# A change to a kernel

A Trainium2 kernel in raw Bass. Each change is traced through the code before it is run; then its result is given, and at the end why.

## The inputs

From the reference program:

~~~python
D_MODEL = 1024
BATCH = 1
SEQ = 256
DEPTH = 1
N_META = 16
BLK = 128
META_BLK = BLK
MLA_HEADS = 6
MLA_Q_RANK = 256
MLA_KV_RANK = 128
MLA_NOPE = 64
MLA_ROPE = 32
MLA_V = 64
ROPE_THETA = 10000.0
DIFF_HEADS = 4
DIFF_QK = 32
DIFF_V = 2 * DIFF_QK
SWA_HEADS = 6
SWA_KV_HEADS = 2
SWA_HD = 64
WINDOW = 128
REL_BUCKETS = 32
REL_MAX_DIST = 128
N_BIAS_HEADS = DIFF_HEADS + SWA_HEADS
D_FF = -(-(8 * D_MODEL) // (3 * 256)) * 256
NEG_INF = -1e30
IN_WIDTHS = (MLA_Q_RANK, MLA_KV_RANK, MLA_ROPE,
             DIFF_HEADS * 2 * DIFF_QK, DIFF_HEADS * 2 * DIFF_QK, DIFF_HEADS * DIFF_V,
             SWA_HEADS * SWA_HD, SWA_KV_HEADS * SWA_HD, SWA_KV_HEADS * SWA_HD)
D_IN = sum(IN_WIDTHS)
IN_OFFSETS = tuple(sum(IN_WIDTHS[:i + 1]) for i in range(len(IN_WIDTHS) - 1))
D_MIX = MLA_HEADS * MLA_V + DIFF_HEADS * DIFF_V + SWA_HEADS * SWA_HD
DN_HEADS = 8
DN_HEAD_DIM = 128
DN_W = DN_HEADS * DN_HEAD_DIM
DN_CONV = 4
DN_CHUNK = 64
NSA_HEADS = 16
NSA_GROUPS = 4
def setup_inputs(seed=0):
    out = dict(first_inputs(seed))
    for name, value in second_inputs(seed + 1).items():
        if name != "x":
            out[name + "_2"] = value
    return out
def setup_inputs(seed=0):
    import zlib
    import numpy as np
    out = dict(_drawn_inputs(seed))
    spreads = {}
    factors = {'attn_norm': 3.239,
     'mla_q_norm': 8.0,
     'mla_kv_norm': 8.0,
     'diff_lambda': 4.817,
     'diff_subln': 5.139,
     'swa_sinks': 22.869,
     'ffn_norm': 3.308,
     'norm_mix_2': 4.436,
     'dn_out_norm_2': 8.0,
     'nsa_q_norm_2': 8.0,
     'nsa_k_norm_cmp_2': 200.0,
     'nsa_k_norm_slc_2': 81.737,
     'nsa_k_norm_win_2': 92.607,
     'cmp_pos_k_2': 8.0,
     'cmp_pos_v_2': 29.24,
     'norm_mlp_2': 12.533}
    for name, (base, spread) in spreads.items():
        noise = np.random.default_rng([zlib.crc32(name.encode()), seed]).standard_normal(out[name].shape)
        drawn = base * np.exp(spread * noise) if base else spread * noise
        out[name] = __import__('jax').numpy.asarray(drawn.astype(out[name].dtype))
    for name, factor in factors.items():
        out[name] = (out[name] * factor).astype(out[name].dtype)
    return out
~~~

## The kernel

This version passes the check below. Parts that the changes do not touch are left out, as marked.

~~~python
import math
from contextlib import ExitStack
import numpy as np
import concourse.bass as bass
from concourse import mybir
F32 = mybir.dt.float32
I32 = mybir.dt.int32
F32R = mybir.dt.float32r
ALU = mybir.AluOpType
ACT = mybir.ActivationFunctionType
AXX = mybir.AxisListType.X
P = 128
# ... lines 13 to 23 left out
BUCKETS, BH = 32, 10
# ... lines 25 to 36 left out
HB = P // 2
# ... lines 38 to 117 left out
def build(nc, consts, params, weights, x, meta, out, line_dram):
    ctx = ExitStack()
    with ctx:
# ... lines 121 to 191 left out
        gates_nsa = [half.rearrange("p (t n) -> p t n", t=TT) for half in (dn["DT"][:, 1024:2048], nsa["cv"][:, 4096:5120])]
# ... lines 193 to 215 left out
            i, n = job_piece[name], 0
            while i < len(PIECES) and n < AHEAD:
                n += PIECES[i].split(".")[0] != "cmp"
                i += 1
            return min(i, at_most.get(name, i))
        def full(eng, name):
            if eng in keep_ahead:
                keep_ahead[eng](beyond(name))
            b, n = jobs[name]
            eng.wait_ge(bank_full[b], n + 1)
        def freed(eng, name):
            if eng in keep_ahead:
                keep_ahead[eng](beyond(name))
            b, n = jobs[name]
            eng.wait_ge(bank_free[b], n + 1)
        def release(ins, name):
            ins.then_inc(bank_free[jobs[name][0]], 1)
        counts = {}
        def signal(ins, name, by=1):
            ins.then_inc(sem(name), by)
            counts[name] = counts.get(name, 0) + by
            return counts[name]
        piece_used = {}
        def used_up(eng, name):
            after = piece_used[name]
            if isinstance(after, tuple):
                eng.wait_ge(sem(after[0]), after[1])
            else:
                b, n = jobs[after]
                eng.wait_ge(bank_full[b], n + 1)
        def loaded(eng, name):
            i = INDEX[name]
            eng.wait_ge(sem(f"piece_in{i % RAW}"), 16 * (i // RAW + 1))
            return raw[:, i % RAW, 0:WIDTHS[name]]
        def split_slot(name):
            if name in APART:
                apart = arena_r[:, apart_at[APART.index(name)]:][:, 0:2 * PIECE]
                return apart[:, 0:PIECE], apart[:, PIECE:2 * PIECE]
            j = PART[name] % SPLIT
            return parts[:, j, 0, 0:WIDTHS[name]], parts[:, j, 1, 0:WIDTHS[name]]
        def slot_free(eng, name):
            if name not in APART and PART[name] >= SPLIT:
                used_up(eng, RING[PART[name] - SPLIT])
        def groups_one():
            got = []
            for qt in range(TT):
                keys = META + P * (qt + 1)
                for name, hs in [("dif", range(0, 2)), ("dif", range(2, 4)), ("swa", range(0, 3)), ("swa", range(3, 6)),
                                 ("mla", range(0, 4)), ("mla", range(4, 6))]:
                    got.append(dict(kind=name, qt=qt, hs=list(hs), keys=keys, meta=META, tiles=qt + 1,
                                    name=f"{name}{qt}_{hs[0]}"))
            return sorted(got, key=lambda g: ("dif", "swa", "mla").index(g["kind"]))
        def groups_two():
            got = []
            for qt in range(TT):
                for g in (0, 2, 4, 6):
                    hs = [g + a + 8 * b for a in range(2) for b in range(2)]
                    got.append(dict(kind="cmp", qt=qt, hs=hs, keys=NC, meta=NC, tiles=0, name=f"cmp{qt}_{g}"))
                    for kind in ("slc", "win"):
                        got.append(dict(kind=kind, qt=qt, hs=hs, keys=P * (qt + 1), meta=0, tiles=qt + 1,
                                        name=f"{kind}{qt}_{g}"))
# ... lines 277 to 285 stand in the diff
            if i == len(G1):
                n_maps = 0
            g["maps"] = [(h, c) for h in g["hs"] for c in range(2)] if g["kind"] == "dif" else [(h, 0) for h in g["hs"]]
            g["first"] = n_maps
            n_maps += len(g["maps"])
            g["last"] = n_maps
            g["span"] = WIDE if g["kind"] == "cmp" else g["keys"]
            g["per"] = 1 if g["kind"] == "dif" else min(len(g["maps"]), 512 // g["span"])
            if i >= len(G1):
                g["per"] = 2
        for G in (G1, G2):
            for i, g in enumerate(G):
                g["i"] = i
                g["difs"] = sum(q["kind"] == "dif" for q in G[:i + 1])
                g["swas"] = sum(q["kind"] == "swa" for q in G[:i + 1])
        def backwards(ps):
            src = ps[:, 0:SEQ]
            return bass.AP(tensor=src.tensor, offset=src.offset + P - 1, ap=[src.ap[0], [P, TT], [-1, P]])
        def score_job(g, n):
            no, at = (n % 2, n // 2) if g["kind"] in ("cmp", "slc", "win") else (n // g["per"], n % g["per"])
            return f"qk_{g['name']}_{no}", g["span"] * at, at == 0, at == g["per"] - 1 or n == len(g["maps"]) - 1
        def heads_v(g, h):
            if g["kind"] in ("mla", "dif", "swa"):
                V = one["V"].rearrange("p (t n) -> p t n", t=3)
                off = {"mla": 64 * h, "dif": 384 + 64 * h, "swa": 640}[g["kind"]]
                return [V[:, 1 + t, off:off + WIDE] for t in range(2)], V[:, 0, off:off + WIDE]
            off = VVAT + {"slc": 0, "win": 256}[g["kind"]] + 64 * (h // 4)
            return [arena[:, off + 512 * t:off + 512 * t + WIDE] for t in range(TT)], None
        def heads_out(g):
            nm, h = len(g["hs"]), g["hs"][0]
            if g["kind"] == "cmp":
                return bank_of("pv_" + g["name"])[:, 0:64 * nm].rearrange("p (h d) -> p h d", h=nm)
            lead = 64 * (h // 3) if g["kind"] == "swa" else 0
            return bank_of("pv_" + g["name"])[:, 0:WIDE * nm].rearrange("p (h d) -> p h d", h=nm)[:, :, lead:lead + 64]
        def heads_qk(g, h, c):
            qs = slice(P * g["qt"], P * g["qt"] + P)
            ks = slice(0, g["keys"])
            if g["kind"] == "mla":
                return (one["qT"].rearrange("p (h n) -> p h n", h=MH)[0:96, h, qs],
                        one["kT"].rearrange("p (h n) -> p h n", h=MH)[0:96, h, ks])
            if g["kind"] == "dif":
                r = 32 * ((2 * h + c) % 4)
                return (one["dqT"].rearrange("p (h n) -> p h n", h=2)[r:r + 32, h // 2, qs],
                        one["dkT"].rearrange("p (h n) -> p h n", h=2)[r:r + 32, h // 2, ks])
            if g["kind"] == "swa":
                r = 64 * (h // 3)
                return (one["sQT"].rearrange("p (h n) -> p h n", h=3)[r:r + 64, h % 3, qs], one["sKT"][r:r + 64, ks])
            r = 64 * (h // 8)
            q = nsa["qT"].rearrange("p (h n) -> p h n", h=KD)[r:r + 64, h % 8, qs]
            if g["kind"] == "cmp":
                return q, kcT[r:r + 64, (h // 4) % 2, :]
            slot = {"slc": 0, "win": 2}[g["kind"]] + (h // 4) % 2
            return q, nsa["KT"].rearrange("p (h n) -> p h n", h=4)[r:r + 64, slot, ks]
        def map_bias(g, h):
            if g["kind"] == "mla":
                return cst("causal")[:, P * (1 - g["qt"]):ALL]
            if g["kind"] == "dif":
                return one["dz"].rearrange("p (h n) -> p h n", h=DH)[:, h, P * (1 - g["qt"]):ALL]
            if g["kind"] == "swa":
                return one["sz0" if g["qt"] == 0 else "sz1"].rearrange("p (h n) -> p h n", h=SH)[:, h, :]
            if g["kind"] == "cmp":
# ... lines 347 to 385 left out
        def _(pe):
# ... lines 387 to 429 left out
            def feature_product(name, cols, ps, acts=hT, ahead_of={}):
                w = [half.rearrange("p (k n) -> p k n", k=KD) for half in split(name)]
# ... lines 432 to 438 left out
            def token_products(unit, tiles, acts, width=512, amid=None, again=False):
                for job, cols in tiles:
                    opened(job)
                for j in range(4):
                    name = f"{unit}.{j}"
                    w = [half.rearrange("p (k n) -> p k n", k=2) for half in split(name)]
# ... lines 445 to 570 left out
            def features(*whats):
                for what in whats:
                    name = "p1_" + what
                    ps = opened(name)
                    cols = real if what[:2] in ("dq", "sq") else every
                    w = ALL if cols is every else SEQ
                    closed(feature_product("in1_" + what, cols, ps[:, 0:w]), name)
                    piece_used["in1_" + what] = name
# ... lines 579 to 698 left out
            def down(what, f0, nf, tag, tiles, acts, ready, before_last=None):
                def halves(f, t):
                    w = split(f"{what}.{f}")
# ... lines 702 to 710 left out
                if f0 + nf == tiles:
                    for t in range(TT):
                        for f in range(f0, f0 + nf):
# ... lines 714 to 720 left out
                            if f == tiles - 1:
                                piece_used[f"{what}.{f}"] = f"{tag}_1_1"
                            else:
                                done_with(f"{what}.{f}", last)
                    return
                ready(f0, nf)
                for f in range(f0, f0 + nf):
                    for t in range(TT):
                        last = halves(f, t)
                    done_with(f"{what}.{f}", last)
# ... lines 731 to 792 left out
            def conv_half(which, place, first, n):
                feature_pair(f"d{which}{first // 4}", n, f"cv_{which}{first // 2 + n}")
# ... lines 795 to 816 left out
                    r = slice(64 * s, 64 * s + 60)
                    ps = opened(f"hidT_{s}")
                    closed(nc.tensor.transpose(ps[:, 0:60], hidT[r, :], ident[r, r]), f"hidT_{s}")
            def compressed_keys_values():
                freed(pe, "hidT_0")
                freed(pe, "hidT_1")
                ps = opened("kvc2")
                for s in range(2):
                    for g in range(NSG):
                        slot = g if s else 2 * (g % 2) + g // 2
                        last = mm(ps[0:NC, 256 * s + 64 * slot:256 * s + 64 * slot + 64], hid[:, s, 15 * g:15 * g + 15],
                                  par("w2k" if s == 0 else "w2v"), start=True, stop=True)
                closed(last, "kvc2")
            def compressed_keys_turned():
                ps = opened("kcT")
                pe.wait_ge(sem("kc_norm"), 1)
                for s in range(2):
                    last = nc.tensor.transpose(ps[:, 16 * s:16 * s + NC], kcn[0:NC, P * s:P * s + P], ident[0:NC, 0:NC])
                closed(last, "kcT")
            def queries_turned():
                pe.wait_ge(sem("nq_norm"), 2)
                for k in range(KD):
                    name = f"nqT_{k}"
                    ps = opened(name)
                    for t in range(TT):
                        last = nc.tensor.transpose(ps[:, P * t:P * t + P], Q[:, t, P * k:P * k + P], ident)
                    closed(last, name)
            def keys_turned():
                pe.wait_ge(sem("nk_norm"), 2)
                for b in range(2):
                    name = f"nkT_{b}"
                    ps = opened(name)
                    for s in range(2):
                        for t in range(TT):
                            src = ksw[:, t, 256 * b + P * s:256 * b + P * s + P]
                            at = SEQ * s + P * t
                            last = nc.tensor.transpose(ps[:, at:at + P], src, ident)
                    closed(last, name)
            limit[0] = "small.0"
            token_products("qnsa0", [("nq0_0", tiles2[0])], hT, again=True)
            limit[0] = None
            small_products(0)
            limit[0] = "small.0"
            tile_turned(1)
            limit[0] = None
            token_products("qnsa0", [("nq0_1", tiles2[1])], hT)
            small_products(1)
            feature_pair("kvc", 0, "kvc_0")
            limit[0] = "qnsa1.2"
            feature_pair("kvc", 1, "kvc_1")
            limit[0] = None
            conv_half("k", 0, 0, 0)
            limit[0] = "qnsa1.3"
            compressed_hidden()
            limit[0] = None
            two_tokens("qnsa1", "nq1", amid={0: compressed_hidden_turned, 1: compressed_keys_values})
            conv_half("k", 0, 0, 1)
            compressed_keys_turned()
            two_tokens("ksw", "nk")
            queries_turned()
            conv_half("k", 0, 4, 0)
# ... lines 878 to 885 stand in the diff
            freed(pe, "nkT_0")
            freed(pe, "nkT_1")
            freed(pe, "nv_0")
            freed(pe, "nv_1")
            pe.wait_ge(sem("alibi"), 16)
            def decay_sums():
                pe.wait_ge(sem("gates"), 1)
                ps = opened("gc")
                for t in range(TT):
                    mm(ps[:, 8 * t:8 * t + 8], cst("upper"), gl[:, t, :], start=True, stop=True)
                closed(mm(ps[:, 16:24], ones[:, :], gl[:, 0, :], start=True, stop=True), "gc")
            def decay_rows(t, q):
                name = f"gr_{t}_{q}"
                ps = opened(name)
                for n in range(GH):
                    last = mm(ps[:, P * n:P * n + P], gl[:, t, GH * q + n:GH * q + n + 1].to_broadcast([P, P]),
# ... lines 902 to 908 stand in the diff
            cv = dnp["cv"].rearrange("p (w h n) -> p w h n", w=3, h=NH2)
            def cv_turn(w, tag):
                for t in range(TT):
                    for q in range(2):
                        name = f"{tag}_{t}_{q}"
                        ps = opened(name)
                        for n in range(GH):
                            last = nc.tensor.transpose(ps[:, P * n:P * n + P], cv[:, w, GH * q + n, P * t:P * t + P], ident)
                        closed(last, name)
            pe.wait_ge(sem("conv_done"), 8)
            cv_turn(0, "kt")
            z_half(0)
            pe.wait_ge(sem("conv_done"), 16)
            cv_turn(1, "vt2")
            pe.wait_ge(sem("conv_done"), 24)
            cv_turn(2, "qt2")
            Kt = dn["Kt"].rearrange("p (t h n) -> p t h n", t=TT, h=NH2)
            for t, q in pairs:
                c = slice(P * t, P * t + P)
                for what in ("qk", "kk"):
                    name = f"{what}_{t}_{q}"
                    ps = opened(name)
                    for n in range(GH):
                        h = GH * q + n
                        last = mm(ps[:, P * n:P * n + P], cv[:, 0, h, c], cv[:, 2 if what == "qk" else 0, h, c],
                                  start=True, stop=True)
                    closed(last, name)
            z_half(1)
            Xc, Yc, Mc = (dn[n].rearrange("p (g h n) -> p g h n", g=4, h=GH) for n in ("Xc", "Yc", "Mc"))
            LT = dn["LT"].rearrange("p (g h n) -> p g h n", g=4, h=GH)
            Yf = dn["Yi"].rearrange("p (g h n) -> p g h n", g=4, h=GH)
            half = [slice(0, HB), slice(HB, P)]
            def block_products(tag, pair, lhs, rhs, blocks=(0, 1)):
                ps = [opened(f"{tag}_{g}") for g in pair]
                last = [None, None]
                for turn_ in range(2):
                    for h in range(GH):
                        for n, g in enumerate(pair):
                            b = turn_ ^ n
                            if b in blocks:
                                last[n] = mm(ps[n][half[b], HB * h:HB * h + HB], lhs(g, h, b), rhs(g, h, b),
                                             start=True, stop=True)
                for n, g in enumerate(pair):
                    closed(last[n], f"{tag}_{g}")
            def lt_block(g, h, b):
                return LT[half[b], g, h, half[b]]
            limit[0] = "gn0.0"
            couples = [(0, 1), (2, 3)]
            for pair in couples:
                pe.wait_ge(sem("y_new"), pair[1] + 1)
                block_products("m0", pair, lt_block, lambda g, h, b: ident[half[b], half[b]])
            for lv in range(1, LEVELS - 1):
                for pair in couples:
                    for g in pair:
                        freed(pe, f"m0_{g}" if lv == 1 else f"x{lv - 1}_{g}")
                    block_products(f"m{lv}", pair, lt_block, lambda g, h, b: Xc[half[b], g, h, :])
                for pair in couples:
                    for g in pair:
                        freed(pe, f"m{lv}_{g}")
                        if lv > 1:
                            freed(pe, f"y{lv - 1}_{g}")
                    block_products(f"x{lv}", pair, lambda g, h, b: Yc[half[b], g, h, :], lambda g, h, b: Mc[half[b], g, h, :],
                                   (0, 1) if lv < LEVELS - 2 else (0,))
                    block_products(f"y{lv}", pair, lambda g, h, b: Mc[half[b], g, h, :], lambda g, h, b: Yc[half[b], g, h, :])
            limit[0] = None
            up, low = half
# ... lines 975 to 1076 left out
        def _(act):
# ... lines 1078 to 1182 left out
            def queries(dst, what, c, scale):
                full(act, f"p1_{what}{c}")
                release(A(dst[:, c, :].rearrange("p (t n) -> p t n", t=TT), backwards(bank_of(f"p1_{what}{c}")), ACT.Copy,
                          scale=scale), f"p1_{what}{c}")
# ... lines 1187 to 1278 left out
            tile_sums(0)
            tile_out(0)
            first_parts(INDEX["small.0"] + 1)
            tile_sums(1)
            first_parts(INDEX["kvc.2"] + 1)
            tile_out(1)
            def small_exponents():
                act.wait_ge(sem("small_in"), 1)
                signal(A(sig[:, :], sig[:, :], ACT.Exp, scale=-1.0), "small_exp")
                signal(A(soft[:, 16:32], soft[:, 16:32], ACT.Exp, scale=-1.0), "small_exp")
                signal(A(soft[:, 48:56], par("a_log"), ACT.Exp), "small_exp")
                act.wait_ge(sem("small_exp"), 3)
                signal(A(soft[:, 16:32], soft[:, 16:32], ACT.Ln, bias=1.0), "small_ln")
            Q = nsa["Q"].rearrange("p (t n) -> p t n", t=TT)
            ksw = nsa["ksw"].rearrange("p (t n) -> p t n", t=TT)
            VV = nsa["VV"].rearrange("p (t n) -> p t n", t=TT)
            cv = dnp["cv"].rearrange("p (w h n) -> p w h n", w=3, h=NH2)
            def conv_pieces(w, first, half):
                first_parts(beyond(f"cv_{'kvq'[w]}{first // 2 + half}"))
            def silu_conv(w, first, half):
                conv_pieces(w, first, half)
                h = first + 2 * half
                act.wait_ge(sem("conv_raw"), 8 * w + h + 2)
                signal(A(cv[:, w, h:h + 2, :], cv[:, w, h:h + 2, :], ACT.Silu), "conv_done", 2)
            def z_out(n):
                Z = dn["Z"].rearrange("p (t n) -> p t n", t=TT)
                for t in range(TT):
                    name = f"z{n}_{t}"
                    full(act, name)
                    release(A(Z[:, t, 512 * n:512 * n + 512], bank_of(name), ACT.Silu), name)
            def queries_out(n):
                for t in range(TT):
                    name = f"nq{n}_{t}"
                    full(act, name)
                    signal(A(q_sq[:, D * t + 512 * n:D * t + 512 * n + 512], bank_of(name), ACT.Square), "q_squares")
                    release(A(Q[:, t, 512 * n:512 * n + 512], bank_of(name), ACT.Copy), name)
            queries_out(0)
            for s in range(2):
                r = slice(64 * s, 64 * s + 60)
                full(act, f"hid_{s}")
                release(A(hidT[r, :], bank_of(f"hid_{s}")[r, 0:P], ACT.Gelu_apprx_tanh), f"hid_{s}")
            for s in range(2):
                full(act, f"hidT_{s}")
                release(A(hid[:, s, :], bank_of(f"hidT_{s}")[:, 0:60], ACT.Copy), f"hidT_{s}")
            queries_out(1)
            small_exponents()
            full(act, "kcT")
            act.wait_ge(sem("kc_zero"), 1)
            release(A(kcT[:, :, 0:NC],
                      bank_of("kcT")[:, 0:32].rearrange("p (s n) -> p s n", s=2)[:, :, 0:NC], ACT.Copy, scale=par("k_cmp")), "kcT")
            for t in range(TT):
                full(act, f"nk_{t}")
                signal(A(nsa["Z"][:, 512 * t:512 * t + 512], bank_of(f"nk_{t}"), ACT.Square), "k_squares")
                release(A(ksw[:, t, :], bank_of(f"nk_{t}"), ACT.Copy), f"nk_{t}")
            turned_out(lambda k: f"nqT_{k}", nsa["qT"].rearrange("p (k n) -> p k n", k=KD), SEQ, lambda k: par("nsa_q"),
                       parted=False)
            for t in range(TT):
                full(act, f"nv_{t}")
                release(A(VV[:, t, :], bank_of(f"nv_{t}"), ACT.Copy), f"nv_{t}")
            KT = nsa["KT"].rearrange("p (h n) -> p h n", h=4)
            for b in range(2):
# ... lines 1340 to 1347 stand in the diff
                signal(A(gcb[:, 32:40], gcb[:, 8:16], ACT.Exp), "gc_exp")
                signal(A(gcb[:, 40:48], gcb[:, 24:32], ACT.Exp), "gc_exp")
# ... lines 1350 to 1359 stand in the diff
                for q in range(2):
                    name = f"kt_{t}_{q}"
                    full(act, name)
                    sqb = dn["LT"].rearrange("p (g n) -> p g n", g=4)[:, 2 * t + q, :]
                    ins = A(sqb, bank_of(name), ACT.Square)
                    if t == 0:
# ... lines 1366 to 1372 stand in the diff
            first_parts(INDEX["gn0.1"] + 1)
            for t in range(TT):
                for q in range(2):
                    name = f"qt2_{t}_{q}"
                    full(act, name)
                    sqb = dn["Yi"].rearrange("p (g n) -> p g n", g=4)[:, 2 * t + q, :]
                    release(A(sqb, bank_of(name), ACT.Square), name)
            z_out(1)
            Xc, Yc, Mc = (dn[n].rearrange("p (g h n) -> p g h n", g=4, h=GH) for n in ("Xc", "Yc", "Mc"))
            Yf = dn["Yi"].rearrange("p (g h n) -> p g h n", g=4, h=GH)
            def blocks_of(bank):
                return bank[:, 0:GH * HB].rearrange("p (h n) -> p h n", h=GH)
            up, low = slice(0, HB), slice(HB, P)
            for lv in range(1, LEVELS - 1):
                for pair in ((0, 1), (2, 3)):
                    for g in pair:
                        rows = slice(0, P) if lv < LEVELS - 2 else up
                        full(act, f"x{lv}_{g}")
                        release(A(Xc[rows, g], blocks_of(bank_of(f"x{lv}_{g}"))[rows], ACT.Copy), f"x{lv}_{g}")
                    for g in pair:
                        name = f"y{lv}_{g}"
                        full(act, name)
                        if lv < LEVELS - 2:
                            release(A(Yc[:, g], blocks_of(bank_of(name)), ACT.Copy), name)
                        else:
                            signal(A(Yf[up, g, :, up], blocks_of(bank_of(name))[up], ACT.Copy), "y_upper")
                            release(A(Yf[low, g, :, low], blocks_of(bank_of(name))[low], ACT.Copy), name)
            for g in range(4):
                name = f"y{LEVELS - 1}_{g}"
                full(act, name)
                release(A(Yf[up, g, :, low], blocks_of(bank_of(name))[up], ACT.Copy, scale=-1.0), name)
            VN = dn["VN"].rearrange("p (w h n) -> p w h n", w=2, h=NH2)
            S1 = dn["DT"][:, 0:1024].rearrange("p (h n) -> p h n", h=NH2)
            for q in range(2):
                full(act, f"vn_0_{q}")
                release(A(VN[:, 0, GH * q:GH * q + GH, :], bank_of(f"vn_0_{q}"), ACT.Copy), f"vn_0_{q}")
            def gate_out(n, t):
                name = f"gn{n}_{t}"
                full(act, name)
                release(A(gates_nsa[n][:, t, :], bank_of(name), ACT.Sigmoid), name)
            for q in range(2):
                full(act, f"s1_{q}")
                ins = A(S1[:, GH * q:GH * q + GH, :], bank_of(f"s1_{q}"), ACT.Copy)
                release(ins, f"s1_{q}")
            for t in range(TT):
                gate_out(0, t)
            for q in range(2):
                full(act, f"vn_1_{q}")
                full(act, f"o_0_{q}")
                release(A(VN[:, 0, GH * q:GH * q + GH, :], bank_of(f"vn_1_{q}"), ACT.Copy), f"vn_1_{q}")
            full(act, "os_1")
            for t in range(TT):
                gate_out(1, t)
            sgd = dn["QKD"].rearrange("p (t n) -> p t n", t=TT)
            for n in range(2):
                for t in range(TT):
                    name = f"gd{n}_{t}"
                    full(act, name)
                    release(A(sgd[:, t, 512 * n:512 * n + 512], bank_of(name), ACT.Sigmoid), name)
            turned_out(lambda k: f"onT_{k}", onT, SEQ)
            turned_out(lambda k: f"odT_{k}", odT, SEQ, lambda k: par("dn_out"))
# ... lines 1434 to 1503 left out
        def _(dve):
# ... lines 1505 to 1792 left out
            def tile_rest(t):
                for n in range(4):
# ... lines 1795 to 1798 left out
                    for j in range(2):
                        k = 2 * n + j
                        half = slice(P * t, P * t + P)
                        ins = V_.scalar_tensor_tensor(out=hT[:, 1, k, half], in0=bank_of(name)[:, P * j:P * j + P],
                                                      scalar=par("norm_mix")[:, k:k + 1], in1=hT[:, 0, k, half].bitcast(F32),
# ... lines 1804 to 1846 left out
            def convolve(which, w, first, n):
                name = f"cv_{which}{first // 2 + n}"
                full(dve, name)
                both = [(first + 2 * n + j, bank_of(name)[:, SEQ * j:SEQ * j + SEQ]) for j in range(2)]
                for h, raw in both:
                    step(V_.tensor_scalar(cv[:, w, h, :], raw, taps[:, 8 * w + h, 3:4], None, ALU.mult))
                settle()
                for back in (1, 2, 3):
                    for h, raw in both:
                        o = cv[:, w, h, back:SEQ]
                        ins = V_.scalar_tensor_tensor(out=o, in0=raw[:, 0:SEQ - back], scalar=taps[:, 8 * w + h, 3 - back:4 - back],
                                                      in1=o, op0=ALU.mult, op1=ALU.add)
                        if back < 3:
                            step(ins)
                        else:
                            signal(ins, "conv_raw")
                    if back < 3:
                        settle()
                release(V_.tensor_copy(scr[:, 512 + n:513 + n], bank_of(name)[:, 0:1]), name)
            convolve("k", 0, 0, 0)
            full(dve, "kvc2")
            kv2 = bank_of("kvc2")
            link(V_.tensor_copy(kcn[0:NC, :], kv2[0:NC, 0:256]))
            dve.wait_ge(sem("vc_zero"), 1)
            for n in range(4):
                a = 256 + 128 * (n % 2)
                ins = V_.tensor_copy(VC[32 * n:32 * n + NC, :, 64 * n:64 * n + 64],
                                     kv2[0:NC, a:a + 128].rearrange("p (g d) -> p g d", g=2))
                if n < 3:
                    step(ins)
                else:
                    release(ins, "kvc2")
            link(V_.tensor_tensor(scr[0:NC, 0:256], kcn[0:NC, :], kcn[0:NC, :], ALU.mult))
            link(V_.tensor_reduce(st[0:NC, 64:68], scr[0:NC, 0:256].rearrange("p (h d) -> p h d", d=ND), AXX, ALU.add))
            inv_rms(st[0:NC, 68:72], st[0:NC, 64:68], ND, st[0:NC, 72:76], st[0:NC, 76:80])
            k4 = kcn[0:NC, :].rearrange("p (h d) -> p h d", d=ND)
            signal(V_.tensor_tensor(k4, k4, bc(st[0:NC, 68:72], [NC, NSG, ND]), ALU.mult), "kc_norm")
            Q = nsa["Q"].rearrange("p (t n) -> p t n", t=TT)
            for n in range(2):
                for t in range(TT):
                    freed(dve, f"nq{n}_{t}")
            dve.wait_ge(sem("q_squares"), 4)
            dve.wait_ge(sem("kc_norm"), 1)
            link(V_.tensor_reduce(st[:, 64:96], q_sq.rearrange("p (h d) -> p h d", d=ND), AXX, ALU.add))
            second_parts(INDEX["ksw.2"] + 1)
            inv_rms(st[:, 96:128], st[:, 64:96], ND, st[:, 128:160], st[:, 160:192])
            link(V_.tensor_scalar(st[:, 96:128], st[:, 96:128], ND ** -0.5, None, ALU.mult))
            second_parts(INDEX["ksw.3"] + 1)
            for t in range(TT):
                v = Q[:, t, :].rearrange("p (h d) -> p h d", d=ND)
                signal(V_.tensor_tensor(v, v, bc(st[:, 96 + 16 * t:112 + 16 * t], [P, NSH, ND]), ALU.mult), "nq_norm")
            convolve("k", 0, 0, 1)
            for t in range(TT):
                freed(dve, f"nk_{t}")
            dve.wait_ge(sem("k_squares"), 2)
            dve.wait_ge(sem("kc_norm"), 1)
            link(V_.tensor_reduce(st[:, 64:80], nsa["Z"][:, 0:1024].rearrange("p (h d) -> p h d", d=ND), AXX, ALU.add))
            link(V_.tensor_scalar(st[:, 64:80], st[:, 64:80], 1.0 / ND, EPS, ALU.mult, ALU.add))
            inv_sqrt(st[:, 36:54], st[:, 62:80], st[:, 128:146], st[:, 160:178])
            for t in range(TT):
                v = nsa["ksw"][:, 512 * t:512 * t + 512].rearrange("p (h d) -> p h d", d=ND)
                signal(V_.tensor_tensor(v, v, bc(st[:, 38 + 8 * t:46 + 8 * t], [P, 8, ND]), ALU.mult), "nk_norm")
            dve.wait_ge(sem("small_ln"), 1)
            link(V_.tensor_scalar(sig[:, :], sig[:, :], 1.0, None, ALU.add))
            link(V_.reciprocal(sig[:, :], sig[:, :]))
            link(V_.scalar_tensor_tensor(out=soft[:, 0:16], in0=soft[:, 0:16], scalar=0.0, in1=soft[:, 16:32],
                                         op0=ALU.max, op1=ALU.add))
            link(V_.tensor_scalar(soft[:, 48:56], soft[:, 48:56], -1.0, None, ALU.mult))
            signal(V_.tensor_tensor(gl[:, :, :], soft[:, 0:16].rearrange("p (t h) -> p t h", t=TT),
                                    soft[:, 48:56].unsqueeze(1).to_broadcast([P, TT, NH2]), ALU.mult), "gates")
            convolve("k", 0, 4, 0)
            for t in range(TT):
# ... lines 1919 to 1926 stand in the diff
                b_ = {"cmp": 0, "slc": 1, "win": 2}[g["kind"]]
                t = g["qt"]
                dve.wait_ge(sem("probs2"), g["last"])
                link(V_.reciprocal(st[:, 24:28], sums[:, c0:c0 + 4]))
                h0 = g["hs"][0]
                gates = sig[:, 16 + 48 * t:64 + 48 * t].rearrange("p (s h b) -> p h s b", s=2, b=3)[:, h0:h0 + 2, :, b_]
                f22 = st[:, 24:28].rearrange("p (h s) -> p h s", s=2)
                link(V_.tensor_tensor(f22, f22, gates, ALU.mult))
                if b_ == 0:
                    link(V_.tensor_scalar(st[:, 24:28], st[:, 24:28], cst("valid")[:, t:t + 1], None, ALU.mult))
                full(dve, name)
                o = nsa["O"][:, D * t:D * t + D].rearrange("p (s h d) -> p h s d", s=2, h=NSH // 2)[:, h0:h0 + 2]
                ps = heads_out(g)
                f4 = bc(st[:, 24:28], [P, 4, ND])
                def halves(v):
                    return v.rearrange("p (h s) d -> p h s d", s=2)
                if b_ == 0:
                    release(V_.tensor_tensor(o, halves(ps), halves(f4), ALU.mult), name)
                    freed(dve, name)
                else:
                    tmp = scr[:, 0:256].rearrange("p (h d) -> p h d", h=4)
                    release(V_.tensor_tensor(tmp, ps, f4, ALU.mult), name)
                    freed(dve, name)
                    link(V_.tensor_tensor(o, o, halves(tmp), ALU.add))
            E4 = dn["DT"].rearrange("p (g n) -> p g n", g=4)
            def decay_sums():
                full(dve, "gc")
                release(V_.tensor_copy(gcb[:, 0:24], bank_of("gc")[:, 0:24]), "gc")
                freed(dve, "gc")
                signal(V_.tensor_tensor(gcb[:, 24:32], gcb[:, 16:24], gcb[:, 0:8], ALU.subtract), "gc_out")
            def decay_rows(t, q):
                name = f"gr_{t}_{q}"
                full(dve, name)
                for n in range(GH):
                    s_ = slice(P * n, P * n + P)
                    h = 8 * t + GH * q + n
                    ins = V_.tensor_scalar(E4[:, 2 * t + q, s_], bank_of(name)[:, s_], gcb[:, h:h + 1], 0.0, ALU.subtract, ALU.min)
                    if n == GH - 1:
                        release(ins, name)
# ... lines 1966 to 1972 stand in the diff
            peaks_of(G2[1])
            for i, g in enumerate(G2):
                if i + 2 < len(G2):
                    peaks_of(G2[i + 2])
                for step_ in extra.get(i, ()):
                    step_()
                if i >= 1:
                    finish_two(G2[i - 1])
            finish_two(G2[-1])
            Kt = dn["Kt"].rearrange("p (t h n) -> p t h n", t=TT, h=NH2)
            Vb = dn["Vb"].rearrange("p (t h n) -> p t h n", t=TT, h=NH2)
            def four(ap, q):
                return ap[:, GH * q:GH * q + GH]
            def heads_of(bank):
                return bank.rearrange("p (h n) -> p h n", h=GH)
            for q in range(2):
                full(dve, f"kt_0_{q}")
                dve.wait_ge(sem("key_squares"), q + 1)
                release(V_.tensor_copy(four(Kt[:, 0], q), heads_of(bank_of(f"kt_0_{q}"))), f"kt_0_{q}")
            for q in range(2):
                freed(dve, f"kt_0_{q}")
                freed(dve, f"kt_1_{q}")
            rk, k2, k1 = st[:, 80:96], st[:, 112:128], st[:, 144:160]
            link(V_.tensor_reduce(st[:, 64:80], dn["LT"].rearrange("p (h d) -> p h d", d=P), AXX, ALU.add))
            inv_rms(rk, st[:, 64:80], 1, st[:, 128:144], st[:, 160:176])
            link(V_.tensor_tensor(k2, rk, rk, ALU.mult))
            signal(V_.tensor_tensor(k2, k2, sig[:, 0:16], ALU.mult), "key_scale")
            dve.wait_ge(sem("key_scale"), 1)
            step(V_.tensor_tensor(k1, st[:, 64:80], rk, ALU.mult))
            dve.wait_ge(sem("gc_exp"), 2)
            step(V_.tensor_tensor(gcb[:, 40:48], gcb[:, 40:48], st[:, 112:120], ALU.mult))
            settle()
            second_parts(INDEX["gn0.0"] + 1)
            for t, q in pairs:
                name = f"vt2_{t}_{q}"
                full(dve, name)
                release(V_.tensor_tensor(four(Vb[:, t], q), heads_of(bank_of(name)), bc(k1[:, 8 * t + GH * q:8 * t + GH * q + GH], [P, GH, P]),
                                         ALU.mult), name)
            for t, q in pairs:
                freed(dve, f"qt2_{t}_{q}")
            link(V_.tensor_reduce(st[:, 64:80], dn["Yi"].rearrange("p (h d) -> p h d", d=P), AXX, ALU.add))
            rq = st[:, 96:112]
            inv_rms(rq, st[:, 64:80], 1, st[:, 128:144], st[:, 160:176])
            link(V_.tensor_scalar(rq, rq, P ** -0.5, None, ALU.mult))
            QKD = dn["QKD"].rearrange("p (g n) -> p g n", g=4)
            LT = dn["LT"].rearrange("p (g n) -> p g n", g=4)
            Xc, Yc, Mc = (dn[n].rearrange("p (g h n) -> p g h n", g=4, h=GH) for n in ("Xc", "Yc", "Mc"))
            up, low = slice(0, HB), slice(HB, P)
            def level(n, rows=slice(0, P)):
                at_ = P + HB * n
                return dn["level"][rows, at_:at_ + HB].unsqueeze(1).to_broadcast([rows.stop - rows.start, GH, HB])
            def blocks_of(bank):
                return bank[:, 0:GH * HB].rearrange("p (h n) -> p h n", h=GH)
            cap = dn["level"][:, 0:P].unsqueeze(1).to_broadcast([P, GH, P])
            dve.wait_ge(sem("level_in"), 16)
            for t, q in pairs:
                g = 2 * t + q
                dve.wait_ge(sem("dec_scaled"), g + 1)
                full(dve, f"qk_{t}_{q}")
                release(V_.tensor_tensor(QKD[:, g, :], bank_of(f"qk_{t}_{q}"), E4[:, g, :], ALU.mult), f"qk_{t}_{q}")
                full(dve, f"kk_{t}_{q}")
# ... lines 2034 to 2131 left out
def shape_constants():
# ... lines 2133 to 2161 left out
    half = BUCKETS // 2
    nf = np.maximum(n, half).astype(np.float32)
    large = half + (np.log(nf / np.float32(half)) / np.float32(math.log(128 / half)) * np.float32(BUCKETS - half)).astype(np.int32)
    bucket = np.where(n < half, n, np.minimum(large, BUCKETS - 1))
# ... lines 2166 to 2203 left out
def laid_weights(a):
    flat = np.empty(TOTAL, np.float32)
    def put(name, value):
# ... lines 2207 to 2211 left out
        for n, part in zip(names, np.split(value, cuts[:-1], axis=1)):
# ... lines 2213 to 2223 left out
    for n, what in enumerate(FEATURES1):
        put("in1_" + what, feat[:, n])
# ... lines 2226 to 2277 left out
~~~

## The check

Each version is built for the chip and then run in the instruction-level simulator with its race detector on. The run must end, and the outputs must be finite and agree with the reference within bounds. A version can fail by a data race, a semaphore race, a deadlock, NaN or inf, wrong values, a read of memory that it has not written, or a refusal by the build. The simulator fills memory that was never written with NaN and refuses most reads of bytes that still belong to an earlier tile. The race detector takes semaphore waits and drains, with what follows from them, as order. Queue order serves between TensorE's matmuls and transposes, except in the row-tile case below; on another engine it does not order a compute instruction's write after an earlier compute instruction's read, whatever the distance. It also counts as data races, when nothing orders them, two engines on one PSUM bank and 32-partition quadrant, reads included; two matmuls from different row tiles of one tiling mode into one bank and quadrant; and two Pool instructions in which different Q7 cores both read or both write the same 16 partitions, the cores being counted from each operand's start partition. A wait on an engine's compute instruction covers its earlier compute instructions. Most reads of SBUF or PSUM bytes last written under another tensor's name are refused, padding included.

## Change 1, to the kernel above

~~~diff
--- before.py
+++ after.py
@@ -277,9 +277,7 @@
             return got
         G1, G2 = groups_one(), groups_two()
         CONVOLVED = [(w, p, first, n) for w, p in (("v", 1), ("q", 2)) for first in (0, 4) for n in range(2)]
-        EARLY = CONVOLVED[:1]
-        FILLERS = CONVOLVED[1:]
-        FILL = [0, 1, 3, 4, 7, 10, 13]
+        FILL = [0, 0, 1, 3, 4, 7, 10, 13]
         DECAYS = [15, 17, 19, 21]
         n_maps = 0
         for i, g in enumerate(G1 + G2):
@@ -878,8 +876,6 @@
             two_tokens("vsw", "nv")
             keys_turned()
             conv_half("k", 0, 4, 1)
-            for what in EARLY:
-                conv_half(*what)
             freed(pe, "kcT")
             for k in range(KD):
                 freed(pe, f"nqT_{k}")
@@ -902,7 +898,9 @@
                               cst("upper"), start=True, stop=True)
                 closed(last, name)
             pairs = [(t, q) for t in range(TT) for q in range(2)]
-            extra = {i: [lambda w=what: conv_half(*w)] for i, what in zip(FILL, FILLERS)}
+            extra = {}
+            for i, what in zip(FILL, CONVOLVED):
+                extra.setdefault(i, []).append(lambda w=what: conv_half(*w))
             extra |= {i: [lambda w=what: decay_rows(*w)] for i, what in zip(DECAYS, pairs)}
             extra[DECAYS[0]].insert(0, decay_sums)
             attention(G2, extra, ahead=2)
@@ -1340,8 +1338,9 @@
                 full(act, f"nkT_{b}")
                 release(A(KT[:, 2 * b:2 * b + 2, :], bank_of(f"nkT_{b}"), ACT.Copy, scale=par("k_slc" if b == 0 else "k_win")),
                         f"nkT_{b}")
-            for half in range(4):
+            for half in range(3):
                 silu_conv(0, 4 * (half // 2), half % 2)
+            conv_pieces(0, 4, 1)
             E4 = dn["DT"].rearrange("p (g n) -> p g n", g=4)
             def decay_exponents():
                 act.wait_ge(sem("gc_out"), 1)
@@ -1350,10 +1349,13 @@
             def decays(g):
                 freed(act, f"gr_{g // 2}_{g % 2}")
                 signal(A(E4[:, g, :], E4[:, g, :], ACT.Exp), "dec_exp")
-            extra = {i + 1: [lambda w=what: conv_pieces(*w[1:])] for i, what in zip(FILL, FILLERS)}
+            extra = {}
+            for i, what in zip(FILL, CONVOLVED):
+                extra.setdefault(i + 1, []).append(lambda w=what: conv_pieces(*w[1:]))
             extra |= {i + 1: [lambda g=g: decays(g)] for g, i in enumerate(DECAYS)}
             extra[DECAYS[0] + 1].insert(0, decay_exponents)
             attention(G2, extra)
+            silu_conv(0, 4, 1)
             full(act, "pv_" + G2[-1]["name"])
             act.dma_start(dn["level"], consts[:, NLATE:NCONST]).then_inc(sem("level_in"), 16)
             for t in range(TT):
@@ -1366,7 +1368,7 @@
                         signal(ins, "key_squares")
                     else:
                         release(ins, name)
-            for what in EARLY + FILLERS:
+            for what in CONVOLVED:
                 silu_conv(*what[1:])
             first_parts(INDEX["gn0.0"] + 1)
             z_out(0)
@@ -1919,8 +1921,6 @@
                 signal(V_.scalar_tensor_tensor(out=X[:, t, :], in0=X[:, t, :], scalar=st[:, 36 + t:37 + t], in1=att1["final"],
                                                op0=ALU.mult, op1=ALU.mult), "x2")
             convolve("k", 0, 4, 1)
-            for what in EARLY:
-                convolve(*what)
             def finish_two(g):
                 c0 = g["first"]
                 name = f"pv_{g['name']}"
@@ -1966,7 +1966,9 @@
                     else:
                         step(ins)
             pairs = [(t, q) for t in range(TT) for q in range(2)]
-            extra = {i: [lambda w=what: convolve(*w)] for i, what in zip(FILL, FILLERS)}
+            extra = {}
+            for i, what in zip(FILL, CONVOLVED):
+                extra.setdefault(i, []).append(lambda w=what: convolve(*w))
             extra |= {i: [lambda w=what: decay_rows(*w)] for i, what in zip(DECAYS, pairs)}
             extra[DECAYS[0]].insert(0, decay_sums)
             peaks_of(G2[0])
~~~

### Trace

1. Hunks in order.
- 277: `EARLY` and `FILLERS` go; `FILL = [0, 0, 1, 3, 4, 7, 10, 13]` now pairs with all eight `CONVOLVED` entries.
- 878: PE no longer runs `conv_half("v", 1, 0, 0)` before attention two (job `cv_v0`, one PSUM bank, piece `dv0`).
- 902: PE's `extra` is built with `setdefault(...).append`.
- 1340: ACT runs three key silus, then `conv_pieces(0, 4, 1)` alone.
- 1350: ACT's `extra` is keyed at i + 1; `silu_conv(0, 4, 1)` follows `attention(G2, extra)` (`cv[:, 0, 6:8]`, `conv_raw`, `conv_done`).
- 1366: the late silu loop runs over `CONVOLVED`.
- 1919: DVE drops the early `convolve`.
- 1966: DVE's `extra` gets the same build.

2. Lists. `CONVOLVED` is v(0,0), v(0,1), v(4,0), v(4,1), then four q. With `FILL` the keys hold: 0 → v(0,0), v(0,1); 1 → v(4,0); 3 → v(4,1); 4, 7, 10, 13 → q. `zip` takes eight and eight, so nothing is cut off. Formerly seven fillers met `[0, 1, 3, 4, 7, 10, 13]`, so only v(0,0) moves. A dict comprehension over a doubled key 0 would have lost v(0,0); `setdefault(i, []).append` keeps both. `lambda w=what` binds each value at definition.

3. Does `extra |= {...DECAYS...}` overwrite a filler? On PE and DVE the keys 15, 17, 19, 21 meet a highest filler of 13. On ACT 16, 18, 20, 22 meet a highest of 14. No key is shared. `extra[DECAYS[0]].insert(0, decay_sums)` still finds its list, and so does ACT's `extra[DECAYS[0] + 1]`. `groups_two` yields 2 × 4 × 3 = 24 groups given TT = 2, so key 22 is reached.

4. Argument orders. `what` is (which, w, first, n). PE calls `conv_half(*w)`, whose signature is `(which, place, first, n)`. DVE calls `convolve(*w)`, signature `(which, w, first, n)`. ACT calls `conv_pieces(*w[1:])`, signature `(w, first, half)`. For the first entry all name `cv_v0`; for the second `cv_v1`. The names agree on the three engines.

5. `conv_raw`. Each `convolve` adds 1 for each of two heads. DVE order stays k(0,0), k(0,1), k(4,0), k(4,1), then `CONVOLVED`. `silu_conv(0, 4, 1)` has h = 6 and waits 8·0 + 6 + 2 = 8, which DVE reaches before its attention. For v(0,0) the wait is 10, for v(0,1) it is 12, and the last q waits 24. Every value is met by increments from one engine, in its order. No wait can be met by another's increment.

6. `conv_done`. ACT adds 2 per silu: three before attention give 6, the moved one gives 8, `CONVOLVED` then carries it to 16 and 24. PE waits 8 before `cv_turn(0, "kt")`, 16 before `vt2`, 24 before `qt2`. The 8 still needs the four key silus. PE reaches it after its attention. Does the moved silu deadlock with that? It waits only on `conv_raw` 8 and sits after ACT's `attention(G2, extra)`, so PE's attention never depends on it. `full(act, "kt_0_0")` comes later than the silu, so the ring does not close.

7. Who touches `cv[:, 0, 6:8]` in the longer gap? DVE writes its raw form in `convolve("k", 0, 4, 1)`; ACT rewrites it in place after attention; PE reads it in `cv_turn` and the `kk`/`qk` products behind `conv_done`. In attention `convolve` writes only w = 1 and 2. The bytes were already occupied by the raw and then silu form across attention, so no new lifetime begins. The v(0,0) slice `cv[:, 1, 0:2]` is written later than before, and its sibling `cv[:, 1, 2:4]` was already written at key 0.

8. The lost ACT wait. The old `silu_conv(0, 4, 1)` made ACT wait for `conv_raw` 8 before attention, thereby covering DVE up to k(4,1). Does an ACT write in attention rely on it? ACT's earlier silus leave `conv_raw` at 6 waited for, and between 6 and 8 DVE runs the `x2` products and k(4,1). ACT's attention code is left out; DVE calls `peaks_of(G2[0])` after `convolve("k", 0, 4, 1)`, and a wait on that result covers the earlier DVE work. That the exponents wait on peaks is suggested by the name, not printed. The first ACT extra is at key 1, after group 0. Little room is left for an uncovered write, though the deciding wait is unseen.

9. Weight pieces. `feature_pair(f"d{which}{first // 4}", n, ...)` makes v(0,0) and v(0,1) two halves of `dv0`. The order of `CONVOLVED` is unchanged, so the pieces are consumed in unchanged order. Can PE wait for `dv0` while ACT waits for PE? ACT's `conv_pieces(0, 4, 1)` is kept and calls `first_parts(beyond("cv_k3"))` where it formerly did; key 1 then asks for `cv_v0` and `cv_v1`, the latter already asked there before. `slot_free` waits on the consumer of an older piece, and PE reaches `cv_v1` after its first score jobs, which need nothing from ACT's group 1 extra. On DVE `full` runs `keep_ahead` before its bank wait, so the low parts that `cv_v0` needs are split before DVE waits for its bank. The repeated `conv_pieces` inside the moved silu comes after those pieces; the late loop already makes such repeated calls for fillers.

10. Banks. The allocator is left out; `jobs` gives (bank, count). No job name is added or lost. A round robin of eight, with score jobs of two banks each, runs qk0, qk1, qk2 (six jobs), `cv_v0`, `cv_v1`, then transposes of group 0 take the bank of qk0. DVE frees the bank of qk0 in its peaks 0, which ACT's exponents need too. DVE reaches both convolutions after peaks 0, 1, 2 and frees both banks before `finish_two(G2[0])`. For `pv` of group 0, DVE must first pass peaks 3 and v(4,0); PE issues qk3 and `cv_v2` before that `pv`, so neither of these waits for it. This holds for that assumed allocator; a fixed table of jobs kept elsewhere would not show.

11. Two convolutions back to back on DVE. v(0,0) ends with `release(V_.tensor_copy(scr[:, 512 + n:513 + n], ...))` at column 512; v(0,1) uses column 513 and other `cv` heads. No bytes are shared. `settle()` precedes each read-modify-write in `convolve`. `finish_two` uses `scr[:, 0:256]`, apart from both. The release is the last bank read, and a release covers the earlier reads on DVE.

12. PE's removed job carried `opened("cv_v0")`. The operands of the attention are guarded by their own waits: `freed(pe, "kcT")`, the `nqT_{k}`, `nkT_0`, `nkT_1`, `nv_0`, `nv_1` and `alibi`. All stay. `VC` comes from DVE's `kvc2` step, long before the probabilities that any `pv` product takes.

13. ACT functions. Exp and Silu now alternate less often, since the last key silu joins the later silus. ScalarE's table sets affect the load count; the Trainium skill says a load is placed before an activation that needs one, so values do not move.

14. Weighing. Counts, names and dict keys close in full; all arithmetic inputs are the same. The riskiest access is the late in-place silu on `cv[:, 0, 6:8]`, closed by `pe.wait_ge(sem("conv_done"), 8)` and ACT's wait for `conv_raw` 8. The remaining doubt is the unseen bank allocator and ACT's attention waits, where a deadlock would be the likeliest failure. The forecast is a pass.

Verdict before the run: it passes the check (chance of passing: 86 in 100).

### Result

The version passed the check. It also gave the right result on a Trainium2 chip.

## Why change 1 passed

A near version deadlocked:

~~~text
DeadlockException: Deadlock detected!
simulate(): machine quiescent with 9 timeline(s) still parked — deadlock:
  Core 0: PE waits for ACT, ACT waits for PE.
  Core 0: PE is stuck at I-4158 (EventSemaphore, just before kernel.py:914): conv_done (Sem148) is 6 and must be >= 8. ACT I-8678 (Activation, kernel.py:1300) would add 2, but comes 6 instructions after I-8670, where ACT is stuck; 8 more instructions would add to it.
  Core 0: ACT is stuck at I-8670 (Activation, kernel.py:1365): bank3_full (Sem103) is 43 and must be >= 44. PE I-4162 (Matmult, kernel.py:914) would add 1, but comes 4 instructions after I-4158, where PE is stuck; 23 more instructions would add to it.
[cut]
~~~

From that version to this one:

~~~diff
--- before.py
+++ after.py
@@ -1356,4 +1356,5 @@
             extra[DECAYS[0] + 1].insert(0, decay_exponents)
             attention(G2, extra)
+            silu_conv(0, 4, 1)
             full(act, "pv_" + G2[-1]["name"])
             act.dma_start(dn["level"], consts[:, NLATE:NCONST]).then_inc(sem("level_in"), 16)
@@ -1368,5 +1369,4 @@
                     else:
                         release(ins, name)
-            silu_conv(0, 4, 1)
             for what in CONVOLVED:
                 silu_conv(*what[1:])
~~~

The change takes the last key silu out of the stretch before attention, so `conv_done` is only 6 while ACT runs attention. PE must have `pe.wait_ge(sem("conv_done"), 8)` met before `cv_turn(0, "kt")`, and ACT must have `full(act, name)` met for each `kt` job that those transposes fill. The added `silu_conv(0, 4, 1)` directly after `attention(G2, extra)` gives the last 2 before ACT asks for any `kt` bank. Its own wait is for `conv_raw` 8, which DVE supplies before its attention, so it does not depend on those transposes.

The near version puts the same call after the `kt` loop. Its message then shows the ring: PE stuck with `conv_done` 6, needing 8; ACT stuck with `bank3_full` 43, needing 44. ACT I-8678, which would add 2, comes after ACT's stuck I-8670, and PE I-4162, which would fill the bank, comes after PE's stuck I-4158. The 8 further instructions that would add fit the eight `CONVOLVED` silus.

The rule comes from the code's waits and from the message: an increment placed behind a wait that needs it never arrives. In the kernel before the change `for half in range(4):` ran all four key silus before attention.

The trace in hindsight. Step 6 decided it: `full(act, "kt_0_0")` comes after the moved silu, so the ring stays open. The near run confirms that ring.

Step 13 is false in "Exp and Silu now alternate less often": three key silus still precede attention's exponents and one follows them, so on the printed lines the changes between Silu and Exp are as many as before.

Step 8 leans on ACT's attention, which is left out; step 10 assumes "a round robin of eight"; step 9 takes DVE to be in `keep_ahead`, whose contents are left out. The simulator pass settles that the check met no race or deadlock there, without confirming the assumed bank order. The Trainium2 run gave the right result as well.

To carry over. When a producer that raises a semaphore is moved later on its engine's queue, check that it still comes before that engine's first wait on work which the other engine holds back until that semaphore's full count.
